# A change to a kernel

A Trainium2 kernel in raw Bass. Each change is traced through the code before it is run; then its result is given, and at the end why.

## The inputs

From the reference program:

~~~python
D_MODEL = 1024
BATCH = 1
SEQ = 512
DEPTH = 2
DEC_BATCH = 8
DEC_SEQ = 1
PAST_LEN = 1024
PAGE_SIZE = 128
N_MIXERS = 2
N_CONV_LAYERS = (DEPTH + 1) // 2
N_ATTN_LAYERS = DEPTH // 2
SC_WIDTH = 3
GROUPS = ((128, 1), (512, 4), (2048, 16))
N_GROUPS = len(GROUPS)
H_SLOT = 8
HEAD_DIM = 64
ATTN_WIDTH = H_SLOT * HEAD_DIM
QKV_WIDTH = N_GROUPS * 3 * ATTN_WIDTH
N_BUCKETS = 32
MAX_DISTANCE = 2048
QB = 128
D_FF = 2816
FFN_CONV_WIDTH = 3
EPS = 1e-6
SCALE = HEAD_DIM ** -0.5
NEG = -1e30
kernel_name = 'hybrid_shortconv_dilated_swa_convffn_step'
_drawn_inputs = setup_inputs
def setup_inputs(seed: int = 0) -> dict:
    key = jax.random.key(seed)
    ks = jax.random.split(key, 24)
    def nrm(k, shape, scale):
        return scale * jax.random.normal(k, shape, jnp.float32)
    buf = [min(win, PAST_LEN) for win, _ in GROUPS]
    return {
        'x_prompt': nrm(ks[0], (BATCH, SEQ, D_MODEL), 1.0),
        'x_sample': nrm(ks[1], (DEC_BATCH, DEC_SEQ, D_MODEL), 1.0),
        'state_sc_conv': nrm(ks[2], (N_CONV_LAYERS, DEC_BATCH, SC_WIDTH - 1, D_MODEL), 1.0),
        'cache_kv_d1': nrm(ks[3], (N_ATTN_LAYERS, DEC_BATCH, buf[0], 2, H_SLOT, HEAD_DIM), 1.0),
        'cache_kv_d4': nrm(ks[4], (N_ATTN_LAYERS, DEC_BATCH, buf[1], 2, H_SLOT, HEAD_DIM), 1.0),
        'cache_kv_d16': nrm(ks[5], (N_ATTN_LAYERS, DEC_BATCH, buf[2], 2, H_SLOT, HEAD_DIM), 1.0),
        'state_ffn_conv': nrm(ks[6], (DEPTH, DEC_BATCH, FFN_CONV_WIDTH - 1, D_FF), 1.0),
        'norm_mix': 1.0 + nrm(ks[7], (DEPTH, D_MODEL), 0.02),
        'norm_ffn': 1.0 + nrm(ks[8], (DEPTH, D_MODEL), 0.02),
        'sc_w_in': nrm(ks[9], (N_CONV_LAYERS, D_MODEL, 3 * D_MODEL), D_MODEL ** -0.5),
        'sc_conv_w': nrm(ks[10], (N_CONV_LAYERS, SC_WIDTH, D_MODEL), SC_WIDTH ** -0.5),
        'sc_w_out': nrm(ks[11], (N_CONV_LAYERS, D_MODEL, D_MODEL), D_MODEL ** -0.5),
        'attn_w_qkv': nrm(ks[12], (N_ATTN_LAYERS, D_MODEL, QKV_WIDTH), D_MODEL ** -0.5),
        'attn_q_norm': 1.0 + nrm(ks[13], (N_ATTN_LAYERS, HEAD_DIM), 0.02),
        'attn_k_norm': 1.0 + nrm(ks[14], (N_ATTN_LAYERS, HEAD_DIM), 0.02),
        'attn_w_out': nrm(ks[15], (N_ATTN_LAYERS, ATTN_WIDTH, D_MODEL), ATTN_WIDTH ** -0.5),
        'rel_bias': nrm(ks[16], (N_BUCKETS, N_GROUPS * H_SLOT), 0.5),
        'ffn_w_gate': nrm(ks[17], (DEPTH, D_MODEL, D_FF), D_MODEL ** -0.5),
        'ffn_w_up': nrm(ks[18], (DEPTH, D_MODEL, D_FF), D_MODEL ** -0.5),
        'ffn_conv_w': nrm(ks[19], (DEPTH, FFN_CONV_WIDTH, D_FF), FFN_CONV_WIDTH ** -0.5),
        'ffn_conv_b': nrm(ks[20], (DEPTH, D_FF), 0.02),
        'ffn_w_down': nrm(ks[21], (DEPTH, D_FF, D_MODEL), D_FF ** -0.5),
    }
def setup_inputs(seed=0):
    import zlib
    import numpy as np
    out = dict(_drawn_inputs(seed))
    spreads = {}
    factors = {'attn_q_norm': 8.0, 'attn_k_norm': 4.128, 'ffn_conv_b': 5.049}
    for name, (base, spread) in spreads.items():
        noise = np.random.default_rng([zlib.crc32(name.encode()), seed]).standard_normal(out[name].shape)
        drawn = base * np.exp(spread * noise) if base else spread * noise
        out[name] = __import__('jax').numpy.asarray(drawn.astype(out[name].dtype))
    for name, factor in factors.items():
        out[name] = (out[name] * factor).astype(out[name].dtype)
    return out
~~~

## The kernel

This version passes the check below. Parts that the changes do not touch are left out, as marked.

~~~python
import math
from contextlib import ExitStack
import numpy as np
import concourse.bass as bass
from concourse import mybir
F32 = mybir.dt.float32
F32R = mybir.dt.float32r
ALU = mybir.AluOpType
ACT = mybir.ActivationFunctionType
AX_X = mybir.AxisListType.X
P = 128
D = 1024
DK = D // P
SEQ = 512
NS = 8
HALF = 260
# ... lines 17 to 22 left out
AW = H * DH
NP_ = AW // P
NG = 3
# ... lines 26 to 81 left out
    def tile(self, it, t):
        return it * self.tiles_per_body + (self.tile0 + t)
# ... lines 84 to 91 left out
        self.eng, self.sem, self.base = eng, sem, 0
# ... lines 93 to 102 left out
def build(nc, x_prompt, x_sample, state_sc, cache1, cache4, cache16, state_ffn, norm_mix, norm_ffn, sc_w_in,
# ... lines 104 to 110 left out
    new_rows = nc.dram_tensor("new_rows", (NP_, 3, NG, NS, P), F32, kind="Internal").ap()
    bias_tab = nc.dram_tensor("bias_tab", (H, P, TBW), F32, kind="Internal").ap()
    with ExitStack() as ctx:
        def sb(name, shape, dt=F32):
            return ctx.enter_context(nc.sbuf_tensor(name, shape, dt))
        def sem(name):
            return ctx.enter_context(nc.semaphore(name))
        x = sb("x", [P, DK, 2, HALF])
        with ExitStack() as same:
            hh = same.enter_context(nc.sbuf_tensor("hh", [P, DK, 2, HALF], F32R))
            hl = same.enter_context(nc.sbuf_tensor("hl", [P, DK, 2, HALF], F32R))
# ... lines 122 to 158 left out
        TT = SEQ + NS
# ... lines 160 to 164 left out
        kv_tok = attn(2 * NG * 4 * 2 * P).rearrange("p (u g t k d) -> p u g t k d", u=2, g=NG, t=4, k=2)
        tb = attn(2 * TBW).rearrange("p (j n) -> p j n", j=2)
        lg = attn(6 * P)
        pr = attn(6 * P)
# ... lines 169 to 175 stand in the diff
        N = ctx.enter_context(nc.psum_tensor("N", [P, 2, 512], F32))
        chunk_loaded = [sem(f"chunk_loaded{s}") for s in range(4)]
# ... lines 178 to 180 left out
        acc_free = sem("acc_free")
# ... lines 182 to 198 left out
        ssq_ready = sem("ssq_ready")
# ... lines 200 to 220 left out
        norm_ready = sem("norm_ready")
# ... lines 222 to 227 left out
        pt_act = sem("pt_act")
        pt_dve = sem("pt_dve")
        o_ready = sem("o_ready")
        o_kept = sem("o_kept")
        kt_ready = sem("kt_ready")
        vt_ready = sem("vt_ready")
# ... lines 234 to 246 stand in the diff
        samp_l = sem("samp_l")
        samp_m = sem("samp_m")
# ... lines 249 to 264 left out
        stages, at = [], (0, 0, [0] * 4)
        for per_body, iters, tiles in ((12, 2, 12), (4, 2, 4), (4, FK // 2, 4), (12, 2, 4),
                                       (9 * NP_, 1, 9 * NP_), (8, 1, 8), (4, FK // 2, 4), (12, 2, 4)):
            stages.append(Stage(*at, per_body, iters, tiles))
            at = stages[-1].end()
        S_IN, S_OUT, S_GU0, S_DN0, S_QKV, S_WO, S_GU1, S_DN1 = stages
        DN_CUT = ((0, 8), (8, 15), (15, 22))
        def split_tiles(st, it, c):
            if (st is S_WO and it == 0) or (st is S_QKV and it == 1):
                return NP_ - 1
# ... lines 275 to 277 left out
        SLOT = NS * P
        def free_slot(i):
# ... lines 280 to 288 stand in the diff
        PT_LAST = (held[:, 0:4 * P], held[:, 4 * P:6 * P])
        W = 2 * NS
        sl, lt = u[0:W, 2:2 + NSC], u[:, 2 + NSC:2 + NSC + NG * W].rearrange("p (g m) -> p g m", g=NG)
        se, pts = cv[0:W, 0:NSC], cv[:, NSC:NSC + NG * W].rearrange("p (g m) -> p g m", g=NG)
        hots = y32[0:NB].rearrange("p h n -> p (h n)")[:, 0:NSC + 2]
        rbs = newh[0:NB, 0:NG * NP_ * W].rearrange("p (g q b h) -> p g q b h", g=NG, q=NP_, b=NS)
        def logit_parts(bank):
            return (bank[0:W, 0, HALF:HALF + P], bank[0:W, 1, HALF:HALF + P], bank[0:W, 1, HALF + P:HALF + P + SK[2]])
# ... lines 297 to 301 left out
        xs_in = big[0:NS, 4 * D:5 * D]
# ... lines 303 to 310 left out
        def _(sp):
# ... lines 312 to 349 left out
            def ffn(layer, gu, dn):
# ... lines 351 to 357 left out
                first = 0
                if layer == 0:
# ... lines 360 to 369 left out
                    first = 4
# ... lines 371 to 384 left out
            def cache_rows(ps, g, kv, dst, done):
                src = caches[g][0].rearrange("b (n s) k h d -> n s b k (h d)", s=GROUPS[g][1])[:, 0, :, kv, :]
                sp.dma_start(dst[0:NBACK[g]], src[:, :, ps * P:(ps + 1) * P]).then_inc(done, 16)
            def fresh_rows(ps, kv, dst, done):
                sp.dma_start(dst[NBACK[2]:SK[2]], new_rows[ps, 1 + kv]).then_inc(done, 16)
            def query_rows(ps, g, dst, done):
                n = P if g < 2 else NBACK[2] + 1
                q = new_rows[ps, 0]
                sp.dma_start(dst[0:n].rearrange("p b d -> p (b d)"),
                             q[g:g + 1].rearrange("g b d -> g (b d)").partition_broadcast(n)
                             .rearrange("p o n -> p (o n)")).then_inc(done, 16)
                if g == 2:
                    sp.dma_start(dst[n:SK[2]], q[0:2]).then_inc(done, 16)
            def pair_rows_out(p):
# ... lines 399 to 403 left out
                for g in (1, 2):
                    o = p_kv[g].rearrange("l b (n c) k h d -> (l b n) c k (h d)", c=NCLS)
                    for c in range(NCLS):
# ... lines 407 to 431 stand in the diff
                elif c == 3:
                    sp.wait_ge(samp_lt, 3 * ps + 2)
                    cache_rows(ps, 1, 1, skv[:, 2], skv_in[2])
                    sp.wait_ge(samp_prod, 3 * ps + 3)
                    cache_rows(ps, 0, 1, skv[:, 1], skv_in[1])
                elif c == 4:
                    sp.wait_ge(samp_lt, 3 * ps + 3)
                    cache_rows(ps, 2, 1, skv[:, 0], skv_in[0])
                    fresh_rows(ps, 1, skv[:, 0], skv_in[0])
            for cc in range(6):
                weights(cc)
            for cc in range(9 * NP_):
                p, c = divmod(cc, 9)
                if cc == 1:
                    sp.wait_ge(yl_ready, DK + FK)
                    for g in range(NG):
# ... lines 448 to 453 left out
                if c == 8:
                    if p == 0:
                        sp.wait_ge(tab_out, 48)
                        sp.wait_ge(chunk_used, S_QKV.chunk0 + 1)
# ... lines 458 to 478 stand in the diff
            pair_rows_out(ps)
            for g in range(NG):
                for kv in range(2):
                    sp.dma_start(s_kv[g][0, :, KEEP[g] - 1, kv].rearrange("b (q h) d -> b q (h d)", q=NP_),
                                 new_rows[:, 1 + kv, NEW.index(g)].rearrange("q b d -> b q d")).then_inc(out_done, 16)
            ffn(1, S_GU1, S_DN1)
        @block.gpsimd
        def _(pool):
# ... lines 487 to 511 left out
            pool.wait_ge(copied, 16 * NS * 5)
# ... lines 513 to 536 left out
        def _(act):
# ... lines 538 to 545 left out
            def split_hi(st, it, c):
                k = split_tiles(st, it, c)
                act.wait_ge(chunk_loaded[c % 4], st.loads(it, c))
                nc.scalar.activation(wh[c % 2][:, 0:k], wraw[:, c % 4, 0:k], ACT.Copy).then_inc(hi_done, 1)
            def step(st, it, c, last=False):
# ... lines 551 to 554 left out
                for di, cc in ahead(st, c):
                    split_hi(st, it + di, cc)
# ... lines 557 to 565 stand in the diff
                act.wait_ge(ms_ready, 2 * norm + 2)
                ch.after(nc.scalar.activation(r[:], r[:], ACT.Ln))
                nc.scalar.activation(r[:], r[:], ACT.Exp, scale=-0.5).then_inc(r_ready, 1)
            def conv_act(v, f, hist, keep, nk, wcol, bcol):
                act.wait_ge(conv_done, v + 1)
                act.wait_ge(rows_kept, v + 1)
                ch.after(nc.scalar.activation(u_rows[:, :, 0:2],
                                              hist[:, :, bass.ds(f, 1)].rearrange("p (b w) o -> p b (w o)", w=2),
                                              ACT.Copy))
                act.wait_ge(u_ready, v + 1)
                if bcol is None:
                    nc.scalar.activation(cv[:], u[:, 0:CO], ACT.Copy,
# ... lines 578 to 583 left out
                nc.scalar.activation(k[:, 16:18].rearrange("p w o -> p (w o)"), u[:, SEQ:SEQ + 2],
                                     ACT.Copy).then_inc(rows_kept, 1)
            def y_hi(n, slot):
                act.wait_ge(y_ready, n + 1)
                nc.scalar.activation(yh_r[:, bass.ds(slot, 1)].rearrange("p o h n -> p (o h) n"), y32[:],
                                     ACT.Copy).then_inc(yh_ready, 1)
# ... lines 590 to 668 left out
            def exp_unit(n):
                act.wait_ge(neg_ready, n + 1)
                nc.scalar.activation(pr[:], lg[:], ACT.Exp, bias=small[:, 1:2], scale=-1.0,
# ... lines 672 to 678 stand in the diff
                    act.wait_ge(norm_ready, q - 1)
                t = inv[:, q % 2, :].rearrange("p (h n) -> p h n", h=2)
                ch.after(nc.scalar.activation(t, N[:, :, 0:HALF], ACT.Ln, bias=small[:, 7:8]))
                nc.scalar.activation(t, t, ACT.Exp, scale=-0.5).then_inc(inv_ready, 1)
            def keep_v(p, g):
# ... lines 684 to 686 left out
                nc.scalar.activation(kv_tok[:, p % 2, g, :, 1, :], N[:, 0, :].rearrange("p (t d) -> p t d", t=4),
                                     ACT.Copy).then_inc(vt_kept, 1)
            def keep_rows(ps, bank):
# ... lines 690 to 696 stand in the diff
                nc.scalar.activation(dst, o32[:].rearrange("p h n -> p (h n)")[:, 0:SEQ]
                                     .rearrange("p (h n) -> p h n", h=2), ACT.Copy).then_inc(yh_ready, 1)
            def sample_exp(ps):
                act.wait_ge(samp_m, ps + 1)
                nc.scalar.activation(se, sl, ACT.Exp, bias=small[0:W, 4:5], scale=-1.0,
                                     accum_out=small[0:W, 5:6]).then_inc(samp_e, 1)
            def sample_y(ps, bank):
                act.wait_ge(samp_v, ps + 1)
                for h2 in range(2):
                    s = slice(h2 * DH, h2 * DH + DH)
                    last = nc.scalar.activation(yh_r[s, ps, :, HP:HALF],
                                                bank[s, 1, HALF + h2:HALF + W:2].rearrange("p (h n) -> p h n", h=2),
                                                ACT.Copy)
                last.then_inc(ys_hi, 1)
            for cc in range(9 * NP_):
                p, c = divmod(cc, 9)
                n0, spare = (p - 1) * 8, acc[:, 1 - cc % 2]
                if p and c == 6:
                    sample_exp(p - 1)
                if p and c >= 1:
                    pt_copy(n0 + c - 1)
                if p and c == 0:
                    keep_v(p - 1, 2)
# ... lines 720 to 725 stand in the diff
                if c in (3, 6):
                    keep_v(p, c // 3 - 1)
                elif c:
                    head_rms(p * 6 + 2 * (c // 3) + c % 3 - 1)
                step(S_QKV, 0, cc)
# ... lines 731 to 735 left out
            p, n0 = NP_ - 1, (NP_ - 1) * 8
            step(S_WO, 0, 0)
# ... lines 738 to 750 stand in the diff
            sample_y(p, acc[:, 1])
            ch.end()
# ... lines 753 to 763 left out
            act.wait_ge(kv_out, 16 * 9 * NP_)
            act.wait_ge(out_done, OUT_ALL)
        @block.vector
        def _(dve):
# ... lines 768 to 779 left out
            def gained(norm, m, n, last=False):
# ... lines 781 to 787 left out
                dve.wait_ge(ssq_ready, n + 1)
                V.tensor_tensor(ssq[:], ssq[:], sq, ALU.add).then_inc(ssq_ready, 1)
            def rms(norm):
                dve.wait_ge(ms_ready, 2 * norm + 1)
                V.tensor_scalar(r[:], N[:, :, 0:HALF], EPS, None, ALU.add).then_inc(ms_ready, 1)
                ch.after(V.memset(ssq[:], 0.0))
                dve.wait_ge(r_ready, norm + 1)
            def residual(st, it, c, par, m, n):
                xm = x[:, bass.ds(m, 1)].rearrange("p o h n -> p (o h) n")
                dve.wait_ge(chunk_used, st.chunk(it, c) + 1)
                V.tensor_tensor(xm, acc[:, par, :, 0:HALF], xm, ALU.add).then_inc(x_ready, 1)
                dve.wait_ge(x_ready, n + 1)
                dve.sem_inc(acc_free, 1)
# ... lines 801 to 816 left out
            V.memset(ssq[:], 0.0).then_inc(ssq_ready, 1)
            V.memset(small[:, 6:7], 0.0).then_inc(acc_free, 2)
            dve.wait_ge(setup_t, 1)
            V.tensor_copy(params[:, 0:7 * DK], N[:, 1, 0:7 * DK]).then_inc(params_ready, 1)
# ... lines 821 to 832 left out
            for v in range(DK):
                it, j = v // 4, v % 4
                for c, dst in enumerate((bb[:], cc_[:], xx)):
# ... lines 836 to 838 left out
                    V.tensor_tensor(dst, src[:, :, 0:HALF], r[:], ALU.mult).then_inc(acc_free, 1)
# ... lines 840 to 847 left out
                dve.wait_ge(acc_free, S_IN.tile(it, 3 * j + 2) + 3)
# ... lines 849 to 865 left out
            def rows_flush(n):
                dve.wait_ge(rows_t, n + 1)
                if n == 0:
                    V.tensor_copy(newh_tok[:, 0:P], N[:, 1, 0:P])
                    V.tensor_copy(newh_tok[0:16, P:2 * P], N[0:16, 1, P:2 * P]).then_inc(rows_tok, 1)
                else:
                    dve.wait_ge(out_done, 16 * (2 if n == 1 else 7 + 2 * NG))
                    nt = 18 * FK // 4
                    V.tensor_copy(newh_tok[0:nt, :], N[0:nt, 1, :]).then_inc(rows_tok, 1)
            for m in range(DK):
# ... lines 876 to 879 left out
                if m == 1:
# ... lines 881 to 883 left out
                    V.tensor_copy(vec_sb_t[:, 1024:1536], N[0:H, 0, :]).then_inc(vec_sb, 1)
# ... lines 885 to 887 left out
            def ffn(layer, gu, dn, v0, x0, next_norm, rows_n):
                pc = PC_L[layer]
                with dve.Fori(0, FK // 2) as it:
                    ch.begin(it, 6)
                    for i in range(2):
# ... lines 893 to 896 left out
                        V.tensor_tensor(u_new, acc[:, 0, :, HP:HALF], sample(r), ALU.mult).then_inc(u_ready, 1)
                        dve.wait_ge(u_ready, f + (v0 + 1))
                        dve.sem_inc(acc_free, 1)
# ... lines 900 to 906 left out
                        dve.sem_inc(acc_free, 1)
# ... lines 908 to 930 left out
                    rms(next_norm)
                    ch.end()
# ... lines 933 to 939 stand in the diff
                s = slice(h2 * DH, h2 * DH + DH)
                dst = o32[s].rearrange("p h n -> p (h n)")[:, 0:SEQ].rearrange("p (i c) -> p i c", c=NCLS)[:, :, cls]
                V.tensor_copy(dst, bank[s, 1, 2 * P:3 * P]).then_inc(o_kept, 1)
# ... lines 943 to 961 left out
            def tile_out(cc):
                p, c = divmod(cc, 9)
                g = c // 3
                dve.wait_ge(chunk_used, S_QKV.chunk(0, cc) + 1)
                a = acc[:, cc % 2]
                if c % 3 < 2:
# ... lines 968 to 973 left out
                    dve.sem_inc(acc_free, 1)
# ... lines 975 to 986 left out
                if p and g == 0:
                    dve.wait_ge(row_t, p)
                ch.after(V.tensor_tensor(new_row(p, 2, g).rearrange("p (h n) -> p h n", h=2), a[:, :, HP:HALF],
                                         sample(r), ALU.mult))
                dve.sem_inc(acc_free, 1)
            def normalise(p, i):
                g, isk = i // 2, i % 2
                q = p * 6 + i
                dve.wait_ge(inv_ready, q + 1)
                o = qka[:, p % 2, i, :]
                a, b = qk_t[:, q % 2, 0:SEQ], inv[:, q % 2, 0:SEQ]
                if not (g == 0 and isk):
                    o = o.rearrange("p (c n) -> p n c", c=NCLS)
# ... lines 1000 to 1007 stand in the diff
                dve.wait_ge(kt_ready, 3 * p + g + 1)
                if p >= 2:
                    dve.wait_ge(kv_out, 16 * 9 * (p - 1))
                V.tensor_copy(kv_tok[:, p % 2, g, :, 0, :], N[:, 1, :].rearrange("p (t d) -> p t d", t=4))                     .then_inc(kt_kept, 1)
            def pair_y(pair):
                dve.wait_ge(yh_ready, pair + (DK + FK + 1))
                V.tensor_tensor(yl_r[:, pair, :, 0:HP], o32[:].rearrange("p h n -> p (h n)")[:, 0:SEQ]
# ... lines 1015 to 1026 stand in the diff
                dve.wait_ge(samp_prod, 3 * ps + g + 1)
                k = skey(ps, g)[0:SK[g]].rearrange("p b (h d) -> p (b h) d", h=2)
                V.tensor_reduce(out=lt[0:SK[g], g, :], in_=k, axis=AX_X, op=ALU.add).then_inc(samp_lt, 1)
            def sample_max(ps, bank):
                dve.wait_ge(samp_l, ps + 1)
                for g, part in enumerate(logit_parts(bank)):
                    ins = V.tensor_scalar(sl[:, SCOL[g]:min(SCOL[g] + SK[g], NSC)], part, -1.0, None, ALU.mult)
                ch.after(ins)
                V.tensor_reduce(out=small[0:W, 4:5], in_=sl, axis=AX_X, op=ALU.min).then_inc(samp_m, 1)
            def sample_norm(ps):
                dve.wait_ge(samp_e, ps + 1)
                ch.after(V.reciprocal(small[0:W, 5:6], small[0:W, 5:6]))
                V.tensor_scalar(se, se, small[0:W, 5:6], None, ALU.mult).then_inc(samp_p, 1)
            def sample_pts(ps, bank):
                dve.wait_ge(samp_pt, ps + 1)
                t = bank[:, 0, HALF:HALF + NG * W].rearrange("p (g m) -> p g m", g=NG)
                V.tensor_copy(pts[:, 0:2], t[:, 0:2])
                V.tensor_copy(pts[0:SK[2], 2], t[0:SK[2], 2]).then_inc(samp_pts, 1)
            def sample_y(ps, bank):
                dve.wait_ge(ys_hi, ps + 1)
                for h2 in range(2):
                    s = slice(h2 * DH, h2 * DH + DH)
                    last = V.tensor_tensor(yl_r[s, ps, :, HP:HALF],
                                           bank[s, 1, HALF + h2:HALF + W:2].rearrange("p (h n) -> p h n", h=2),
# ... lines 1051 to 1054 left out
            dve.wait_ge(rb_in, 32)
            dve.wait_ge(rows_t, 2)
# ... lines 1057 to 1063 stand in the diff
                def between(p=p, c=c, spare=spare):
                    if c in (2, 3, 4):
# ... lines 1066 to 1081 stand in the diff
                if p and c < 8:
                    unit_softmax(n0 + c, between)
                if c in (3, 6):
                    keep_k(p, c // 3 - 1)
# ... lines 1086 to 1094 stand in the diff
                dve.wait_ge(chunk_used, S_WO.chunk(0, m) + 1)
                V.tensor_tensor(xm, acc[:, m % 2, :, 0:HALF], xm, ALU.add).then_inc(acc_free, 1)
            p, n0 = NP_ - 1, (NP_ - 1) * 8
            part_residual(0)
            splits(S_WO, 0, 0)
            keep_k(p, 2)
            for n in range(8):
# ... lines 1102 to 1125 stand in the diff
            def last_residual(m):
                if m == 0:
                    dve.wait_ge(acc_free, S_WO.tile(0, DK) + 2)
                dve.wait_ge(wo_used, m + 1)
                V.tensor_tensor(x[:, m], (M, N)[m % 2][:, :, 0:HALF], x[:, m], ALU.add).then_inc(x_ready, 1)
# ... lines 1131 to 1147 left out
            V.tensor_copy(ys_tok.rearrange("p (h n) -> p h n", h=2), M[0:NS]).then_inc(fin_s, 1)
        @block.tensor
        def _(pe):
            T = nc.tensor
            def transpose(out, in_):
                k = in_.shape[0]
                return T.transpose(out, in_, ident[0:k, 0:k])
            def products(st, it, c, par, nk, xh, xl, k0, first, last, inserts=None, free_d=2):
                g = st.chunk(it, c)
                pe.wait_ge(split_done, g + 5)
                for k in range(nk):
                    if inserts and k in inserts:
                        inserts[k]()
                    for n, (w, a) in enumerate(((wh, xh), (wh, xl), (wl, xh))):
                        for h2 in range(2):
                            ins = T.matmul(acc[:, par, h2, 0:HALF], w[c % 2][:, k, :], a[:, k0 + k, h2, :],
                                           start=(first and k == 0 and n == 0),
                                           stop=(last and k == nk - 1 and n == 2))
                ins.then_inc(chunk_used, 1)
            def free_acc(st, it, t, d=2):
                pe.wait_ge(acc_free, st.tile(it, t) + (3 - d))
            def mean_square(norm):
                pe.wait_ge(ssq_ready, (norm + 1) * DK + 1)
# ... lines 1171 to 1173 left out
            def first_chunk(norm):
                def at(k):
                    pe.wait_ge(hl_ready, norm * DK + k + 1)
                    if k == DK - 1:
                        mean_square(norm)
                return {k: (lambda k=k: at(k)) for k in range(DK)}
# ... lines 1180 to 1218 left out
            k_step(acc[:, 1], 1, DK - 1, hh, hl, False, True).then_inc(chunk_used, 1)
# ... lines 1220 to 1254 left out
            for c in range(2):
                k_step(acc[:, c], c, DK - 1, yh_r, yl_r, False, True).then_inc(chunk_used, 1)
# ... lines 1257 to 1259 left out
            transpose(N[0:16, 1, P:2 * P], newh[:, P:P + 16]).then_inc(rows_t, 1)
# ... lines 1261 to 1275 left out
            def ffn(layer, gu, dn, y0, norm):
# ... lines 1277 to 1288 left out
                with pe.Fori(0, 2) as it:
                    for c in range(12):
# ... lines 1291 to 1298 left out
                        products(dn, it, c, (c // 3) % 2, k1 - k0, yh_r, yl_r, k0, c % 3 == 0, c % 3 == 2, waits)
                pe.wait_ge(rows_tok, layer + 2)
            ffn(0, S_GU0, S_DN0, DK, 1)
            def unit_logits(n):
                h2, cls = UNITS[n % 8]
                k = qka[:, (n // 8) % 2]
                s = slice(h2 * DH, h2 * DH + DH)
                cq = slice(cls * P, (cls + 1) * P)
                if n:
                    pe.wait_ge(neg_ready, n)
                T.matmul(M[:, 0, :], k[s, 0, cq], k[s, 1, :], start=True, stop=True)
                T.matmul(M[:, 1, 0:P], k[s, 2, cq], k[s, 3, cq], start=True, stop=True)
                T.matmul(M[:, 1, P:2 * P], k[s, 4, cq], k[s, 5, cq], start=True, stop=True).then_inc(s_ready, 1)
            def unit_transpose(n):
                pe.wait_ge(p_ready, n + 1)
                for j in range(6):
                    ins = transpose(N[:, j // 4, (j % 4) * P:(j % 4 + 1) * P], pr[:, j * P:(j + 1) * P])
                ins.then_inc(pt_ready, 1)
            def unit_values(n, bank=M, pt=PT):
                h2, cls = UNITS[n % 8]
                v = kv_tok[:, (n // 8) % 2, :, :, 1]
                if n:
                    pe.wait_ge(o_kept, n)
                pe.wait_ge(pt_act, n + 1)
                pe.wait_ge(pt_dve, n + 1)
                s = slice(h2 * DH, h2 * DH + DH)
                out = bank[s, 1, 2 * P:3 * P]
                T.matmul(out, v[:, 1, cls, s], pt[1][:, 0:P], start=True, stop=False)
                T.matmul(out, v[:, 2, cls, s], pt[1][:, P:2 * P], start=False, stop=False)
                for t in range(4):
                    lo, hi = 32 * t, min(32 * t + 64, P)
                    ins = T.matmul(out[:, lo:hi], v[:, 0, t, s], pt[0][:, t * P + lo:t * P + hi],
                                   start=False, stop=(t == 3))
                ins.then_inc(o_ready, 1)
            def head_sums(q):
                pe.wait_ge(qsq_ready, q + 1)
                for h2 in range(2):
                    ins = T.matmul(N[:, h2, 0:HALF], head_ones[:], sq[:, h2, :], start=True, stop=True)
                ins.then_inc(qms_ready, 1)
            def n_read(p, c):
                if c % 3 == 1:
                    if p or c > 1:
                        pe.wait_ge(vt_kept, 3 * p + c // 3)
                        pe.wait_ge(kt_kept, 3 * p + c // 3)
                else:
                    pe.wait_ge(inv_ready, 6 * p + 2 * (c // 3) + (1 if c % 3 == 2 else 0))
            def kv_transpose(p, g):
                pe.wait_ge(acc_free, S_QKV.tile(0, 9 * p + 3 * g + 2) + 3)
                for t in range(4):
                    ins = transpose(N[:, 0, t * P:(t + 1) * P], v_t[:, (3 * p + g) % 2, t * P:(t + 1) * P])
                ins.then_inc(vt_ready, 1)
                pe.wait_ge(norm_ready, 6 * p + 2 * g + 2)
# ... lines 1351 to 1359 stand in the diff
                    pe.wait_ge(hots_in, 16 * 5)
                else:
                    pe.wait_ge(ys_lo, ps)
                pe.wait_ge(samp_lt, 3 * ps + 3)
                for g, part in enumerate(logit_parts(bank)):
# ... lines 1365 to 1373 left out
            def sample_probs(ps, bank):
                pe.wait_ge(samp_p, ps + 1)
                for g in range(NG):
                    n = SK[g]
                    ins = transpose(bank[0:n, 0, HALF + g * W:HALF + (g + 1) * W], se[:, SCOL[g]:SCOL[g] + n])
                ins.then_inc(samp_pt, 1)
            def sample_values(ps, bank, b0, b1):
                if b0 == 0:
                    pe.wait_ge(samp_pts, ps + 1)
                    if ps < NP_ - 1:
                        pe.wait_ge(skv_in[1], 80 * ps + 80)
                        pe.wait_ge(skv_in[2], 32 * ps + 32)
                        pe.wait_ge(skv_in[0], 80 * ps + 80)
                    else:
                        pe.wait_ge(last_v_in, 16 * 4)
                for b in range(b0, b1):
                    for g in range(NG):
                        n = SK[g]
                        ins = T.matmul(bank[:, 1, HALF + 2 * b:HALF + 2 * b + 2], sval(ps, g)[0:n, b, :],
# ... lines 1393 to 1437 stand in the diff
                    pe.wait_ge(samp_m, p)
                if p and c == 8:
# ... lines 1440 to 1446 stand in the diff
                    pe.wait_ge(row_kept, NP_)
                products(S_WO, 0, m, m % 2, NP_ - 1, yh_r, yl_r, 0, True, True)
# ... lines 1449 to 1454 stand in the diff
            row_transpose(p, acc[:, 1])
            pe.wait_ge(tb_in, 16 * NP_)
            for n in range(8):
# ... lines 1458 to 1478 stand in the diff
            free_acc(S_GU1, 0, 0)
            pe.wait_ge(split_done, S_GU1.chunk(0, 0) + 5)
            for m in range(DK):
                if m >= 2:
                    pe.wait_ge(x_ready, m + (3 * DK - 1))
                for i, (w, a) in enumerate(((wo_h, yh_r), (wo_h, yl_r), (wo_l, yh_r))):
                    for h2 in range(2):
                        ins = T.matmul((M, N)[m % 2][:, h2, 0:HALF], w[:, m, :], a[:, NP_ - 1, h2, :],
                                       start=(i == 0), stop=(i == 2))
                ins.then_inc(wo_used, 1)
                if m >= 2:
                    pe.wait_ge(hl_ready, m + (3 * DK - 1))
                    k_step(acc[:, 0], 0, m - 2, hh, hl, m == 2, False)
# ... lines 1492 to 1499 left out
            k_step(acc[:, 0], 0, DK - 1, hh, hl, False, True).then_inc(chunk_used, 1)
# ... lines 1501 to 1541 left out
~~~

## The check

Each version is built for the chip and then run in the instruction-level simulator with its race detector on. The run must end, and the outputs must be finite and agree with the reference within bounds. A version can fail by a data race, a semaphore race, a deadlock, NaN or inf, wrong values, a read of memory that it has not written, or a refusal by the build. The simulator fills memory that was never written with NaN and refuses most reads of bytes that still belong to an earlier tile.

## Change 1, to the kernel above

~~~diff
--- before.py
+++ after.py
@@ -169,7 +169,8 @@
         o32 = t1
         skv = sb("skv", [P, 3, NS, P])
         samp = sb("samp", [P, 3 * NG, NS])
-        row_kv = sb("row_kv", [3 * NG * NS, P])
+        row_q = sb("row_q", [NG * NS, P])
+        row_kv = sb("row_kv", [2 * NG * NS, P])
         rb = sb("rb", [NB + 1, NG * H])
         acc = ctx.enter_context(nc.psum_tensor("acc", [P, 2, 2, 512], F32))
         M = ctx.enter_context(nc.psum_tensor("M", [P, 2, 512], F32))
@@ -234,13 +235,17 @@
         kt_kept = sem("kt_kept")
         vt_kept = sem("vt_kept")
         kv_out = sem("kv_out")
+        rowq_t = sem("rowq_t")
+        rowq_kept = sem("rowq_kept")
+        rowq_out = sem("rowq_out")
         row_t = sem("row_t")
         row_kept = sem("row_kept")
         row_out = sem("row_out")
         hots_in = sem("hots_in")
         samp_rb = sem("samp_rb")
         skv_in = [sem(f"skv_in{i}") for i in range(3)]
-        last_q_in = sem("last_q_in")
+        last_q_in = [sem(f"last_q_in{i}") for i in range(2)]
+        last_k_in = sem("last_k_in")
         last_v_in = sem("last_v_in")
         samp_prod = sem("samp_prod")
         samp_lt = sem("samp_lt")
@@ -280,9 +285,9 @@
             o = 6 * P + i * SLOT
             return held[:, o:o + SLOT].rearrange("p (b d) -> p b d", b=NS)
         def skey(ps, g):
-            return skv[:, (0, 2, 0 if ps < NP_ - 1 else 1)[g]]
+            return free_slot(0) if ps == NP_ - 1 and g == 2 else skv[:, (0, 2, 0)[g]]
         def squery(ps, g):
-            return skv[:, 1] if ps < NP_ - 1 else free_slot(g)
+            return free_slot(g) if ps == NP_ - 1 and g else skv[:, 1]
         def sval(ps, g):
             return skv[:, (1, 2, 0)[g]] if ps < NP_ - 1 else free_slot(NG + g)
         PT = (lg[:, 0:4 * P], lg[:, 4 * P:6 * P])
@@ -407,25 +412,29 @@
                         sp.dma_start(o[:, c, :, cols], kv_tok[:, p % 2, g, c]).then_inc(kv_out, 16)
             def bias_load(p):
                 sp.dma_start(tb, bias_tab[2 * p:2 * p + 2].rearrange("h p w -> p h w")).then_inc(tb_in, 16)
+            def query_rows_to_dram(ps):
+                sp.wait_ge(rowq_kept, ps + 1)
+                sp.dma_start(new_rows[ps, 0].rearrange("g b d -> (g b) d"), row_q[:]).then_inc(rowq_out, 16)
             def rows_to_dram(ps):
                 sp.wait_ge(row_kept, ps + 1)
-                sp.dma_start(new_rows[ps].rearrange("k g b d -> (k g b) d"), row_kv[:]).then_inc(row_out, 16)
+                sp.dma_start(new_rows[ps, 1:3].rearrange("k g b d -> (k g b) d"), row_kv[:]).then_inc(row_out, 16)
             def sample_loads(ps, c):
                 if c == 0:
                     if ps:
                         sp.wait_ge(samp_v, ps)
                     cache_rows(ps, 0, 0, skv[:, 0], skv_in[0])
+                    sp.wait_ge(rowq_out, 16 * (ps + 1))
+                    query_rows(ps, 0, skv[:, 1], skv_in[1])
                     cache_rows(ps, 1, 0, skv[:, 2], skv_in[2])
                     rows_to_dram(ps)
                 elif c == 1:
-                    sp.wait_ge(row_out, 16 * (ps + 1))
-                    query_rows(ps, 0, skv[:, 1], skv_in[1])
                     pair_rows_out(ps)
                     sp.wait_ge(samp_prod, 3 * ps + 1)
                     query_rows(ps, 1, skv[:, 1], skv_in[1])
                 elif c == 2:
                     sp.wait_ge(samp_lt, 3 * ps + 1)
                     cache_rows(ps, 2, 0, skv[:, 0], skv_in[0])
+                    sp.wait_ge(row_out, 16 * (ps + 1))
                     fresh_rows(ps, 0, skv[:, 0], skv_in[0])
                     sp.wait_ge(samp_prod, 3 * ps + 2)
                     query_rows(ps, 2, skv[:, 1], skv_in[1])
@@ -458,21 +467,24 @@
                     else:
                         sp.wait_ge(neg_ready, 8 * p)
                     bias_load(p)
+                    query_rows_to_dram(p)
                 weights(cc + 6)
             ps = NP_ - 1
             sp.wait_ge(samp_v, ps)
             cache_rows(ps, 0, 0, skey(ps, 0), skv_in[0])
+            sp.wait_ge(rowq_out, 16 * (ps + 1))
+            query_rows(ps, 0, squery(ps, 0), skv_in[1])
             cache_rows(ps, 1, 0, skey(ps, 1), skv_in[2])
-            cache_rows(ps, 2, 0, skey(ps, 2), skv_in[1])
             sp.wait_ge(chunk_used, S_QKV.chunk0 + 9 * NP_)
+            query_rows(ps, 1, squery(ps, 1), last_q_in[0])
+            query_rows(ps, 2, squery(ps, 2), last_q_in[1])
+            cache_rows(ps, 2, 0, skey(ps, 2), last_k_in)
             weights(9 * NP_ + 6)
             rows_to_dram(ps)
             for g in range(NG):
                 cache_rows(ps, g, 1, sval(ps, g), last_v_in)
             sp.wait_ge(row_out, 16 * (ps + 1))
-            for g in range(NG):
-                query_rows(ps, g, squery(ps, g), last_q_in)
-            fresh_rows(ps, 0, skey(ps, 2), skv_in[1])
+            fresh_rows(ps, 0, skey(ps, 2), last_k_in)
             fresh_rows(ps, 1, sval(ps, 2), last_v_in)
             weights(9 * NP_ + 7)
             sp.dma_start(wo_raw, wo[:, NP_ - 1, :].rearrange("p (m n) -> p m n", m=DK)).then_inc(wo3_in, 16)
@@ -557,9 +569,12 @@
             def gained(norm, m, n):
                 act.wait_ge(x_ready, n + 1)
                 c = GAIN[norm]
-                act.wait_ge(ssq_ready, n + 1)
+                if norm != 3:
+                    act.wait_ge(ssq_ready, n + 1)
                 nc.scalar.activation(hh[:, bass.ds(m, 1)], x[:, bass.ds(m, 1)], ACT.Copy,
                                      scale=params[:, bass.ds(m + c, 1)]).then_inc(h_ready, 1)
+                if norm == 3:
+                    act.wait_ge(ssq_ready, n + 1)
                 nc.scalar.activation(sq, x[:, bass.ds(m, 1)].rearrange("p o h n -> p (o h) n"),
                                      ACT.Square).then_inc(sq_ready, 1)
             def rms(norm):
@@ -672,7 +687,7 @@
                                      accum_out=small[:, 2:3]).then_inc(e_ready, 1)
             def pt_copy(n, pt=PT):
                 act.wait_ge(pt_ready, n + 1)
-                nc.scalar.activation(pt[1], N[:, 1, 0:256], ACT.Copy).then_inc(pt_act, 1)
+                nc.scalar.activation(pt[0], N[:, 0, :], ACT.Copy).then_inc(pt_act, 1)
             def head_rms(q):
                 act.wait_ge(qms_ready, q + 1)
                 if q >= 2:
@@ -690,7 +705,12 @@
                 act.wait_ge(row_t, ps + 1)
                 if ps:
                     act.wait_ge(row_out, 16 * ps)
-                nc.scalar.activation(row_kv[:], bank[0:3 * NG * NS, 0, HALF:HALF + P], ACT.Copy).then_inc(row_kept, 1)
+                nc.scalar.activation(row_kv[:], bank[0:2 * NG * NS, 0, HALF:HALF + P], ACT.Copy).then_inc(row_kept, 1)
+            def keep_queries(ps, bank):
+                act.wait_ge(rowq_t, ps + 1)
+                if ps:
+                    act.wait_ge(rowq_out, 16 * ps)
+                nc.scalar.activation(row_q[:], bank[0:NG * NS, 0, HALF:HALF + P], ACT.Copy).then_inc(rowq_kept, 1)
             def pair_y(pair):
                 act.wait_ge(o_kept, pair * 8 + 8)
                 dst = yh_r[:, pair, :, 0:HP]
@@ -720,6 +740,8 @@
                     keep_rows(p - 1, spare)
                 if p and c < 8:
                     exp_unit(n0 + c)
+                if c == 8:
+                    keep_queries(p, spare)
                 if p and c == 8:
                     pair_y(p - 1)
                     sample_y(p - 1, spare)
@@ -738,13 +760,13 @@
             keep_v(p, 2)
             keep_rows(p, acc[:, 1])
             for n in range(8):
+                if n == 6:
+                    sample_exp(p)
                 exp_unit(n0 + n)
-                if n == 7:
-                    sample_exp(p)
                 if n < 7:
                     step(S_WO, 0, n + 1)
                 pt_copy(n0 + n, PT_LAST)
-                if n == 5:
+                if n == 4:
                     act.wait_ge(wo3_in, 16)
                     nc.scalar.activation(wo_h, wo_raw, ACT.Copy).then_inc(wo3_hi, 1)
             pair_y(p)
@@ -933,7 +955,7 @@
             ffn(0, S_GU0, S_DN0, DK, 2 * DK, 2, 1)
             def unit_pt(n, pt=PT):
                 dve.wait_ge(pt_ready, n + 1)
-                V.tensor_copy(pt[0], N[:, 0, :]).then_inc(pt_dve, 1)
+                V.tensor_copy(pt[1], N[:, 1, 0:256]).then_inc(pt_dve, 1)
             def unit_o(n, bank=M):
                 h2, cls = UNITS[n % 8]
                 dve.wait_ge(o_ready, n + 1)
@@ -1000,8 +1022,8 @@
                     a = a.rearrange("p (n c) -> p n c", c=NCLS)
                     b = b.rearrange("p (n c) -> p n c", c=NCLS)
                 V.scalar_tensor_tensor(out=o, in0=a, scalar=gq[:, isk:isk + 1], in1=b, op0=ALU.mult, op1=ALU.mult)
-                if p and i == 0:
-                    dve.wait_ge(row_t, p)
+                if p and i < 2:
+                    dve.wait_ge(*((row_t, p) if isk else (rowq_t, p)))
                 V.scalar_tensor_tensor(out=new_row(p, isk, g), in0=qk_t[:, q % 2, SEQ:TT], scalar=gq[:, isk:isk + 1],
                                        in1=inv[:, q % 2, SEQ:TT], op0=ALU.mult, op1=ALU.mult).then_inc(norm_ready, 1)
             def keep_k(p, g):
@@ -1015,12 +1037,14 @@
                                 .rearrange("p (h n) -> p h n", h=2), yh[:, pair, :, 0:HP],
                                 ALU.subtract).then_inc(yl_ready, 1)
             def key_products(ps, g):
-                if ps < NP_ - 1:
-                    dve.wait_ge(skv_in[(0, 2, 0)[g]], (80 * ps + 16, 32 * ps + 16, 80 * ps + 48)[g])
+                if ps < NP_ - 1 or g == 0:
                     dve.wait_ge(skv_in[1], 80 * ps + (16, 32, 64)[g])
                 else:
-                    dve.wait_ge(skv_in[(0, 2, 1)[g]], (80 * ps + 16, 32 * ps + 16, 80 * ps + 32)[g])
-                    dve.wait_ge(last_q_in, 16 * 4)
+                    dve.wait_ge(last_q_in[g - 1], 16 * g)
+                if ps < NP_ - 1 or g < 2:
+                    dve.wait_ge(skv_in[(0, 2, 0)[g]], (80 * ps + 16, 32 * ps + 16, 80 * ps + 48)[g])
+                else:
+                    dve.wait_ge(last_k_in, 32)
                 k = skey(ps, g)[0:SK[g]]
                 V.tensor_tensor(k, k, squery(ps, g)[0:SK[g]], ALU.mult).then_inc(samp_prod, 1)
             def key_sums(ps, g):
@@ -1057,7 +1081,7 @@
             for b in range(NS):
                 last = V.tensor_copy(rbs[:, :, :, b, :], rb[0:NB, :].rearrange("p (g q h) -> p g q h", g=NG, q=NP_))
             last.then_inc(samp_rb, 1)
-            NORM = {2: 0, 3: 1, 5: 2, 6: 3, 8: 4}
+            NORM = {1: 0, 2: 1, 4: 2, 5: 3, 7: 4, 8: 5}
             for cc in range(9 * NP_):
                 p, c = divmod(cc, 9)
                 n0, spare = (p - 1) * 8, acc[:, 1 - cc % 2]
@@ -1066,16 +1090,14 @@
                         key_sums(p - 1, c - 2)
                     if c in (1, 2, 3):
                         key_products(p - 1, c - 1)
+                    if c == 5:
+                        sample_max(p - 1, spare)
                     if c == 6:
                         sample_norm(p - 1)
-                if c in NORM:
-                    normalise(p, NORM[c])
+                    if c == 7:
+                        sample_pts(p - 1, spare)
                 if p and c == 0:
                     keep_k(p - 1, 2)
-                if p and c == 5:
-                    sample_max(p - 1, spare)
-                if p and c == 7:
-                    sample_pts(p - 1, spare)
                 if p and c >= 1:
                     unit_pt(n0 + c - 1)
                     unit_o(n0 + c - 1)
@@ -1086,9 +1108,9 @@
                 if p and c == 8:
                     pair_y(p - 1)
                     sample_y(p - 1, spare)
+                if c in NORM:
+                    normalise(p, NORM[c])
                 tile_out(cc)
-                if c == 8:
-                    normalise(p, 5)
                 splits(S_QKV, 0, cc)
             def part_residual(m):
                 xm = x[:, m]
@@ -1102,24 +1124,26 @@
                 def between(n=n):
                     if n:
                         unit_o(n0 + n - 1, N)
-                    if n in (3, 4, 5):
-                        key_sums(p, n - 3)
-                    if n in (2, 3, 4):
-                        key_products(p, n - 2)
+                    if n in (0, 2, 3):
+                        key_products(p, max(0, n - 1))
+                    if n in (1, 3, 4):
+                        key_sums(p, (0, 1, 2)[(1, 3, 4).index(n)])
+                    if n == 5:
+                        sample_max(p, acc[:, 1])
+                if n == 6:
+                    sample_norm(p)
                 unit_softmax(n0 + n, between)
                 if n < 7:
                     part_residual(n + 1)
-                if n == 6:
-                    sample_max(p, acc[:, 0])
+                if n == 7:
+                    sample_pts(p, acc[:, 1])
                 unit_pt(n0 + n, PT_LAST)
-                if n == 5:
+                if n == 4:
                     dve.wait_ge(wo3_hi, 1)
                     dve.wait_ge(kv_out, 16 * 9 * p)
                     V.tensor_tensor(wo_l, wo_raw, wo_h.bitcast(F32), ALU.subtract).then_inc(wo3_lo, 1)
                 if n < 7:
                     splits(S_WO, 0, n + 1)
-            sample_norm(p)
-            sample_pts(p, acc[:, 1])
             unit_o(n0 + 7, N)
             pair_y(p)
             sample_y(p, acc[:, 1])
@@ -1351,9 +1375,12 @@
                 for t in range(4):
                     ins = transpose(N[:, 1, t * P:(t + 1) * P], qka[:, p % 2, 2 * g + 1, t * P:(t + 1) * P])
                 ins.then_inc(kt_ready, 1)
+            def query_row_transpose(ps, bank):
+                transpose(bank[0:NG * NS, 0, HALF:HALF + P],
+                          samp[:, 0:NG].rearrange("p t b -> p (t b)")).then_inc(rowq_t, 1)
             def row_transpose(ps, bank):
-                transpose(bank[0:3 * NG * NS, 0, HALF:HALF + P],
-                          samp[:].rearrange("p t b -> p (t b)")).then_inc(row_t, 1)
+                transpose(bank[0:2 * NG * NS, 0, HALF:HALF + P],
+                          samp[:, NG:3 * NG].rearrange("p t b -> p (t b)")).then_inc(row_t, 1)
             def sample_logits(ps, bank):
                 if ps == 0:
                     pe.wait_ge(samp_rb, 1)
@@ -1393,45 +1420,42 @@
                                        pts[0:n, g, 2 * b:2 * b + 2], start=(g == 0), stop=(g == NG - 1))
                 if b1 == NS:
                     ins.then_inc(samp_v, 1)
-            first = first_chunk(2)
             for cc in range(9 * NP_):
                 p, c = divmod(cc, 9)
                 n0, spare = (p - 1) * 8, acc[:, 1 - cc % 2]
-                def at(k, p=p, c=c, n0=n0, spare=spare):
-                    if p == 0 and c == 0:
-                        first[k]()
-                    if p and c in (5, 7, 8) and k == 2:
-                        pe.wait_ge(acc_free, S_QKV.tile(0, 9 * p + c) + 2)
-                        if c == 5:
-                            sample_logits(p - 1, spare)
-                        elif c == 7:
-                            sample_probs(p - 1, spare)
-                        else:
-                            sample_values(p - 1, spare, 0, 4)
-                    if p and c == 8 and k == 3:
-                        sample_values(p - 1, spare, 4, NS)
-                    if p and c and k == 2:
-                        n_read(p, c)
-                        unit_transpose(n0 + c - 1)
-                    if p and c and c < 8 and k == 3:
-                        unit_logits(n0 + c)
-                    if p and c and k == 4:
-                        unit_values(n0 + c - 1)
-                    if p and c == 0 and k == 4:
+                def at(p=p, c=c, n0=n0, spare=spare):
+                    if p and c == 0:
                         n_read(p, 0)
                         kv_transpose(p - 1, 2)
                         row_transpose(p - 1, spare)
-                    if p and c == 0 and k == 5:
                         pe.wait_ge(tb_in, 16 * p)
                         unit_logits(n0)
-                    if c and k == 6:
-                        if not p:
-                            n_read(p, c)
-                        if c % 3:
-                            head_sums(p * 6 + 2 * (c // 3) + c % 3 - 1)
-                        else:
-                            kv_transpose(p, c // 3 - 1)
+                    if p and c:
+                        n_read(p, c)
+                        unit_transpose(n0 + c - 1)
+                        if c < 8:
+                            unit_logits(n0 + c)
+                        unit_values(n0 + c - 1)
+                    if not p:
+                        n_read(p, c)
+                    if c % 3:
+                        head_sums(p * 6 + 2 * (c // 3) + c % 3 - 1)
+                    elif c:
+                        kv_transpose(p, c // 3 - 1)
+                    if p and c in (5, 7, 8) or c == 8:
+                        pe.wait_ge(acc_free, S_QKV.tile(0, 9 * p + c) + 2)
+                    if p and c == 5:
+                        sample_logits(p - 1, spare)
+                    if p and c == 7:
+                        sample_probs(p - 1, spare)
+                    if c == 8:
+                        pe.wait_ge(norm_ready, 6 * p + 5)
+                        query_row_transpose(p, spare)
+                    if p and c == 8:
+                        sample_values(p - 1, spare, 0, NS)
                 free_acc(S_QKV, 0, cc)
+                if p and c == 0:
+                    pe.wait_ge(rowq_kept, p)
                 if p and c == 1:
                     pe.wait_ge(row_kept, p)
                 if p and c == 6:
@@ -1440,7 +1464,7 @@
                     pe.wait_ge(samp_pts, p)
                 if p >= 2 and c == 0:
                     pe.wait_ge(ys_lo, p - 1)
-                products(S_QKV, 0, cc, cc % 2, DK, hh, hl, 0, True, True, {k: (lambda k=k: at(k)) for k in range(DK)})
+                products(S_QKV, 0, cc, cc % 2, DK, hh, hl, 0, True, True, first_chunk(2) if cc == 0 else {3: at})
             def part_products(m):
                 free_acc(S_WO, 0, m)
                 if m == 1:
@@ -1449,6 +1473,7 @@
             p, n0 = NP_ - 1, (NP_ - 1) * 8
             pe.wait_ge(yl_ready, DK + FK + p)
             pe.wait_ge(ys_lo, p)
+            pe.wait_ge(rowq_kept, NP_)
             part_products(0)
             n_read(NP_, 0)
             kv_transpose(p, 2)
@@ -1458,21 +1483,26 @@
                 unit_logits(n0 + n)
                 if n:
                     unit_values(n0 + n - 1, N, PT_LAST)
+                if n == 5:
+                    pe.wait_ge(acc_free, S_WO.tile(0, 5) + 3)
+                    sample_logits(p, acc[:, 1])
                 if n == 6:
-                    pe.wait_ge(acc_free, S_WO.tile(0, 6) + 3)
-                    sample_logits(p, acc[:, 0])
+                    pe.wait_ge(samp_m, NP_)
                 if n < 7:
                     part_products(n + 1)
+                else:
+                    pe.wait_ge(acc_free, S_WO.tile(0, 7) + 3)
+                    sample_probs(p, acc[:, 1])
+                    sample_values(p, acc[:, 1], 0, 4)
                 if n:
                     pe.wait_ge(o_kept, n0 + n)
-                if n == 0:
+                else:
                     pe.wait_ge(vt_kept, 3 * NP_)
                     pe.wait_ge(kt_kept, 3 * NP_)
                 unit_transpose(n0 + n)
-            pe.wait_ge(acc_free, S_WO.tile(0, 7) + 3)
-            sample_probs(p, acc[:, 1])
+            sample_values(p, acc[:, 1], 4, 6)
             unit_values(n0 + 7, N, PT_LAST)
-            sample_values(p, acc[:, 1], 0, NS)
+            sample_values(p, acc[:, 1], 6, NS)
             pe.wait_ge(yl_ready, DK + FK + NP_)
             pe.wait_ge(ys_lo, NP_)
             pe.wait_ge(wo3_lo, 1)
~~~

### Trace

1. The hunks in order:
- SBUF: new `row_q` [24,128]; `row_kv` drops from 72 rows to 48.
- Semaphores: `rowq_t`, `rowq_kept`, `rowq_out`, `last_k_in`, and two `last_q_in`.
- `skey`/`squery`: for the last pair, key 2 goes to `free_slot(0)` and query 0 to `skv[:, 1]`.
- SP: query rows leave separately and `query_rows(ps, 0)` is issued earlier. The last pair's loads are reordered.
- ACT: `gained` for norm 3 waits `ssq_ready` after `hh`; `pt_copy` takes `N[:,0,:]`. `keep_queries` is added; `sample_exp` and the `wo_h` copy move one unit.
- DVE: `unit_pt` takes `N[:,1,0:256]`. `normalise` for i = 0..4 moves a chunk earlier, after softmax; in the main loop `sample_max` and `sample_pts` move into `between`.
- PE: two row transposes, one insert at k=3, last-pair sample work at n=5 and n=7 in `acc[:,1]`.

2. Row layout. The old copy filled `new_rows[ps]` as "(k g b)" from `samp` "(t b)", so t = 3k+g and t 0..2 are queries. The new transposes read `samp[:, 0:NG]` (24 rows) and `samp[:, NG:3*NG]` (48 rows), which match `row_q` and `row_kv` and the DRAM slices `[ps,0]` and `[ps,1:3]`. SBUF grows 512 bytes per partition, which is small.

3. Is every query row written before `query_row_transpose`? It runs in chunk c=8 after `norm_ready >= 6p+5`. Each `normalise` increments once, and `NORM` gives i=0..4 by c=7, so queries i=0,2,4 are done. At p=0 the count 5 is also reached at c=7. `row_transpose(p-1)` follows `kv_transpose`, which waits `norm_ready` 6(p-1)+6 and the last v tile. Both are covered.

4. Is `samp` overwritten too early? `normalise(p,0)` waits `rowq_t >= p`; `normalise(p,1)` waits `row_t >= p`; the v row waits `row_t` at g=0. Later queries and keys follow those waits in DVE order. `row_transpose` at chunk (p,0) reads t=3..8 and i=0 at c=1 writes t=0, so they are disjoint. Closed.

5. PSUM banks at c=8. `acc_free` begins at 2, so `tile(cc)+2` means tile cc-1 is freed: spare is no longer read by `tile_out`. The query transpose writes spare bank 0, columns 260:388; ACT reads them in `keep_queries`. `sample_values` writes spare bank 1, another bank. The next write to that parity is chunk (p+1,0), which waits `rowq_kept, p+1`. After p=3, cc=35, spare is `acc[:,0]`, and `part_products(0)` follows `wait_ge(rowq_kept, NP_)`. `sample_pts` at c=7 reads the other parity, and chunk 8 waits `samp_pts, p`. No collision.

6. Can SP hang at c=8? `query_rows_to_dram(p)` waits `rowq_kept` before `weights(cc+6)`. Weights to cc+5 are already issued, and PE needs only chunk cc plus the earlier loads. ACT `keep_queries` precedes `step`, but PE chunk 8 emits `rowq_t` at k=3, needing ACT's `pt_copy` (earlier in ACT's c=8), DVE's `unit_pt`, `qsq_ready` of tile 7 and `norm_ready`. None depends on ACT's later step: ACT's part in `qsq_ready` of tile 7 and in `norm_ready` is done in its c=7. At cc=35 the same holds.

7. Middle trip, p=2, c=5 (n0=8). PE: `n_read` inv 15, transpose unit 12, logits 13, values 12, `head_sums(15)`, then `sample_logits` (samp_lt 6, from `key_sums` at c=2,3,4). DVE: `unit_pt`, `unit_o`, softmax 13 with `sample_max` inside waiting `samp_l`, then `normalise(2,3)` waiting inv 16. ACT: `pt_copy(12)`, `exp_unit(13)`, `head_rms(15)` waiting norm 14, done at c=4. Nothing PE issues before `samp_l` waits for softmax 13. No cycle. At c=7 `sample_probs` waits `samp_p` from c=6, then `sample_pts` follows in `between`. At c=8 no softmax runs and no `between` action is lost.

8. Is N safe when `head_sums` moves next to `unit_values`? `unit_values` waits `pt_act` and `pt_dve`, so both readers of N have finished. For p=0, `n_read(0,c)` guards it from c=2 on, and at c=1 `head_sums` itself waits `qsq_ready`; chunk 0 takes `first_chunk(2)` and needs no `at`. `kv_transpose` at c=3 needs `norm_ready` 6p+2, reached at c=2.

9. `normalise` right after tile q: does it read `qk_t` too early? It waits `inv_ready q+1`, which descends from `qsq_ready`. The `tile_out` lines are left out, so how that increment is tied to the sample columns is unseen. The `inv` slot is reused only after `norm_ready q-1`.

10. Swapped probability copies. ACT writes `pt[0]` from bank 0 and DVE `pt[1]` from bank 1: widths 512 and 256 match, banks differ. `PT` lies in `lg`; ACT's exp read of it is before `pt_ready` through e_ready, p_ready and the transpose. The next DVE write of `lg` follows `o_ready`, which follows `pt_act`. For `PT_LAST`, transpose n waits `o_kept n0+n`, so values n-1 are finished.

11. Loads. Pair 0: `skv_in[1]` gets query0 16, query1 32, query2 64, value 80, matching the waits. `query_rows(ps,0)` into `skv[:,1]` follows `samp_v, ps`, the last reader of the old value. `fresh_rows` still follows `row_out`. Last pair: `skv_in[1]` 256 for g=0; `last_q_in[0]` 16; `last_q_in[1]` 32 (two DMAs); `last_k_in` 32 (cache plus fresh). Each wait is for the full total, so the Trainium skill's "DMA: Bandwidth & Descriptors" warning about partial increments from DMAs in flight is met. Writes to `held` come after `chunk_used S_QKV.chunk0 + 9*NP_`, the last read of `hh`/`hl` in that stage.

12. Last-pair trips. DVE products g=0,1,2 at n=0,2,3; sums at n=1,3,4; every sum follows its product. n=5: PE waits `acc_free tile 5 + 3` (`part_residual(5)` at n=4), writes logits to `acc[:,1]`; `sample_max` reads them while `part_products(6)` writes `acc[:,0]`. n=6: ACT `sample_exp`, DVE `sample_norm`; PE waits `samp_m, 4` before `part_products(7)` reuses `acc[:,1]`. n=7: tile 7 freed at DVE n=6, then `sample_probs`. `sample_values(0,4)` waits `samp_pts`, issued after softmax 7, which needs logits 7, values 6 and ACT exp 7, all earlier. `unit_pt(7)` comes after `sample_pts`, so no cycle. Values 4..6 and 6..8 are whole groups, with unit 7 going to bank N between.

13. Key 2 at n=3 needs `weights(9*NP_+6)` first. That reuses raw slot 2, last holding S_WO chunk 2, which is split before then. `wo3_in` at n=4 needs `weights(+7)`, slot of S_WO chunk 3, also split already. Where `wo_raw` and `wo_h` lie is left out; only the DVE line `kv_out, 16*9*p` shows, and it moves along unchanged.

14. `gained` at norm 3: `hh` may overlay `held`. Its `x_ready` wait follows `last_residual`, hence `wo_used`, hence all PE sample and unit reads. `sq` is still guarded by `ssq_ready` before Square. Closed.

15. No fault was found. The riskiest new access is the query transpose into spare bank 0, closed by `acc_free ... + 2` before it and `rowq_kept` before the next products. Residual risk lies in left-out aliases of `wo_h` and in `tile_out`. The forecast is a pass.

Verdict before the run: it passes the check (chance of passing: 83 in 100).

### Result

The version passed the check. It also gave the right result on a Trainium2 chip.

## Why change 1 passed

A near version deadlocked:

~~~text
DeadlockException: Deadlock detected!
simulate(): machine quiescent with 45 timeline(s) still parked — deadlock:
  core 0 I-11254: parked on SemWait { wait: SyncWait { sync_type: semaphore, id: 106, ant_name: Some("chunk_used"), wait_mode: sem_ge_reg, wait_value: None, wait_reg: Some("Pool_tmp_782") }, receive_overhead_ns: 8 }
  core 0 I-1530: parked on SemWait { wait: SyncWait { sync_type: semaphore, id: 151, ant_name: Some("neg_ready"), wait_mode: sem_ge_imm, wait_value: Some(6), wait_reg: None }, receive_overhead_ns: 8 }
[cut]
~~~

From that version to this one:

~~~diff
--- before.py
+++ after.py
@@ -1091,12 +1091,12 @@
                     if c in (1, 2, 3):
                         key_products(p - 1, c - 1)
+                    if c == 5:
+                        sample_max(p - 1, spare)
                     if c == 6:
                         sample_norm(p - 1)
+                    if c == 7:
+                        sample_pts(p - 1, spare)
                 if p and c == 0:
                     keep_k(p - 1, 2)
-                if p and c == 5:
-                    sample_max(p - 1, spare)
-                if p and c == 7:
-                    sample_pts(p - 1, spare)
                 if p and c >= 1:
                     unit_pt(n0 + c - 1)
~~~

The riskiest place is the DVE's `sample_max` at c = 5. On PE, `at` issues `unit_transpose(n0 + 4)`, `unit_logits(n0 + 5)`, `unit_values(n0 + 4)` and only then `sample_logits`, the source of `samp_l`. `unit_values` first waits `pt_dve`, which `unit_pt(n0 + 4)` on DVE increments.

The near version called `sample_max` before that `unit_pt`. DVE then waited for `samp_l` while PE waited for `pt_dve`: a cycle. `unit_softmax(5)` was never reached, so `neg_ready` stayed below 6. That fits the parked wait for `neg_ready` 6, likely `exp_unit(5)` on ACT at p = 1, c = 5. The `chunk_used` wait is likely Pool starving behind it. The printed part of the message, which is cut after two of its 45 parked timelines, names neither `samp_l` nor `pt_dve`; that pair of waits is read from the code.

Here `sample_max` sits in `between`, passed to `unit_softmax(n0 + c, between)`, after `unit_pt` and `unit_o`. PE needs nothing from softmax 5 before it issues `sample_logits`. `sample_pts` at c = 7 has the same shape: `sample_probs` also follows `unit_values`. The near run stopped before showing that second cycle, so it is not run.

The deciding rule comes from the code: on each in-order engine stream, a wait must not precede the increment that its producer needs.

The trace in hindsight. The forecast was right. Step 7 decided it: it walked PE and DVE at c = 5, with `unit_pt` before the softmax that holds `sample_max`, and found no cycle.

One false detail, in step 7: "waiting norm 14, done at c=4". `NORM` gives i = 0 at c = 1 and i = 1 at c = 2, so at p = 2 the count 14 is reached at c = 2; c = 4 makes it 15. The conclusion stands.

Step 9 rested on the left-out part of `tile_out`, step 13 on the unseen placement of `wo_raw` and `wo_h`, and step 14 on a guess that `hh` may overlay `held`. The pass shows no fault from these in the simulated run, and the chip result was right.

To carry over. When a DVE step that waits on a PE result is moved within an interleaved chunk, list what PE issues before that result and check that whatever DVE supplies for those waits, such as `pt_dve`, comes ahead of the moved step.
